# A change to a kernel

A Trainium2 kernel in raw Bass. Each change is traced through the code before it is run; then its result is given, and at the end why.

## The inputs

From the reference program:

~~~python
D_MODEL = 1024
BATCH = 1
SEQ = 1024
DEPTH = 1
PLE_DIM = 256
MLA_HEADS = 8
QK_NOPE = 64
QK_ROPE = 32
V_HEAD = 64
Q_LORA = 384
KV_LORA = 256
ROPE_THETA = 10000.0
Q_BLOCK = 128
SSM_WIDTH = 512
SSM_GROUP = 16
SSM_GROUPS = SSM_WIDTH // SSM_GROUP
SSM_STATE = 64
DT_MIN = 1e-3
DT_MAX = 1e-1
D_FF = 2816
LN_EPS = 1e-5
RMS_EPS = 1e-6
ALPHA = (2.0 * DEPTH) ** 0.25
BETA = (8.0 * DEPTH) ** -0.25
MLA_WIDTH = MLA_HEADS * V_HEAD
SPLIT_POINTS = (Q_LORA,
                Q_LORA + KV_LORA,
                Q_LORA + KV_LORA + QK_ROPE,
                Q_LORA + KV_LORA + QK_ROPE + SSM_WIDTH,
                Q_LORA + KV_LORA + QK_ROPE + SSM_WIDTH + D_MODEL)
IN_COLS = Q_LORA + KV_LORA + QK_ROPE + SSM_WIDTH + 2 * D_MODEL
_first_inputs = first_inputs
_narrow_inputs = first_inputs
CTX_LEN = 256
GRID_W = 64
N_MIXERS = 4
BRANCH_W = D_MODEL // 2
MIX_W = N_MIXERS * BRANCH_W
HEAD_DIM = 64
N_HEADS_A = BRANCH_W // HEAD_DIM
A_CONV = 4
RG_C = 8.0
B_CONV = 3
def setup_inputs(seed=0):
    out = dict(first_inputs(seed))
    for name, value in second_inputs(seed + 1).items():
        if name != "x":
            out[name + "_2"] = value
    return out
def setup_inputs(seed=0):
    import zlib
    import numpy as np
    out = dict(_drawn_inputs(seed))
    spreads = {}
    factors = {'ctx_2': 64.0,
     'c_ctx_2': 64.0,
     'mod_b_2': 8.0,
     'norm_g_2': 8.0,
     'a_wr_2': 64.0,
     'a_br_2': 64.0,
     'a_wi_2': 52.696,
     'a_bi_2': 64.0,
     'a_lam_2': 40.088,
     'b_conv_2': 3.737,
     'c_conv_2': 25.252,
     'c_ln_g_2': 200.0,
     'c_ln_b_2': 200.0,
     'c_pw_2': 7.765,
     'c_pw_b_2': 200.0,
     'd_w_2': 4.682,
     'd_b_2': 200.0,
     'd_scale_2': 31.169,
     'a_conv_2': 8.0}
    for name, (base, spread) in spreads.items():
        noise = np.random.default_rng([zlib.crc32(name.encode()), seed]).standard_normal(out[name].shape)
        drawn = base * np.exp(spread * noise) if base else spread * noise
        out[name] = __import__('jax').numpy.asarray(drawn.astype(out[name].dtype))
    for name, factor in factors.items():
        out[name] = (out[name] * factor).astype(out[name].dtype)
    return out
~~~

## The kernel

This version passes the check below. Parts that the changes do not touch are left out, as marked.

~~~python
import itertools
import numpy as np
import concourse.bass as bass
from concourse import mybir
from concourse.alu_op_type import AluOpType as ALU
F32 = mybir.dt.float32
F32R = mybir.dt.float32r
I32 = mybir.dt.int32
ACT = mybir.ActivationFunctionType
AX = mybir.AxisListType
ALPHA = 2.0 ** 0.25
LN_EPS = 1e-5
RMS_EPS = 1e-6
SCALE = (64 + 32) ** -0.5
MAGIC = 12582912.0
NRAW, NSPLIT, NHS, NTMP = 3, 5, 5, 5
KB = 1024
# ... lines 18 to 23 stand in the diff
        self.sem, self.step, self.n, self.at, self.strict = sem, step, 0, {}, False
    def inc(self, *event):
        self.n += self.step
        self.at[event] = self.n
        return self.sem, self.step
    def same(self, *event):
        self.at[event] = self.n
# ... lines 31 to 35 left out
    def wait_ge(self, *events):
        for sem, value in events:
            if value > self.seen.get(sem.name, 0):
                self.seen[sem.name] = value
                self.do.wait_ge(sem, value)
class Silent:
    def wait_ge(self, *a, **k):
        return self
# ... lines 44 to 48 left out
        self.n, self.at, self.ends, self.slot, self.before = n, 0, {}, {}, {}
    def resize(self, n):
        at = self.at % self.n
        self.at, self.n = at if at < n else 0, n
    def restart(self):
        self.at, self.ends = 0, {}
    def take(self, use, *ends):
        i = self.at % self.n
        self.at += 1
        self.slot[use], self.before[use] = i, self.ends.get(i, ())
        self.ends[i] = ends
        return i
    def free(self, use):
        return [sig(*event) for sig, *event in self.before.get(use, ())]
class Units:
    def __init__(self, kinds):
        self.kinds, self.taken, self.halved, self.left = kinds, 0, 0, set()
        self.limit = len(kinds)
    def take(self):
        self.taken += 1
        return self.taken - 1
# ... lines 70 to 86 left out
def half(h):
    return slice(512 * h, 512 * h + 512)
def group3(out, pairs, first=True, last=True):
    flat = [p for (lh, ll), (rh, rl) in pairs for p in ((lh, rh), (lh, rl), (ll, rh))]
    return [(out, l, r, first and i == 0, last and i == len(flat) - 1) for i, (l, r) in enumerate(flat)]
def group(out, pairs, first=True, last=True):
    return [(out, l, r, first and i == 0, last and i == len(pairs) - 1) for i, (l, r) in enumerate(pairs)]
def build(nc, t, plan):
# ... lines 95 to 100 left out
    mm = signal("matmul_done", 1)
    ac = signal("activation_done", 1)
    ve = signal("vector_done", 1)
    po = signal("pool_done", 1)
    w_hi = signal("weight_hi_done", 1)
    w_lo = signal("weight_lo_done", 1)
    def dma(name):
        return signal("dma_" + name, 16)
    def at(name, kb, shape, dt):
        return nc.alloc_sbuf_tensor_at(name, shape, dt, offset=base + int(kb * KB))
    def scratch(name, shape):
        return nc.dram_tensor(name, shape, F32).ap()
    PS = nc.alloc_psum_tensor("PS", [128, 8, 512], F32)
# ... lines 114 to 118 left out
    MOD = at("MOD", 54.5, [128, 24, 2], F32)
    COLB = at("COLB", 54.75, [128, 320], F32)
    X = at("X", 56, [128, 8, 1024], F32)
    XS = at("XS", 88, [128, 2, 8, 1024], F32R)
    XSf = at("XSf", 88, [128, 2, 8, 1024], F32)
    TMP = at("TMP", 192, [128, NTMP, 512], F32)
    HELD = at("HELD", 202, [128, 2, 512], F32)
    CVS = at("CVS", 206, [128, 8, 4], F32R)
    HS = at("HS", 152, [128, NHS, 2, 1024], F32R)
# ... lines 128 to 163 left out
    KF = at("KF", 156, [64, 1024], F32)
# ... lines 165 to 167 left out
    PT = at("PT", 160, [128, 2, 2, 8, 256], F32R)
# ... lines 169 to 172 left out
    GYB = at("GYB", 120, [128, 8, 1024], F32)
# ... lines 174 to 184 stand in the diff
    GG = at("GG", 72.25, [128, 1024], F32)
    YY = at("YY", 76.25, [128, 1024], F32)
    UU = at("UU", 80.25, [128, 1054], F32)
# ... lines 188 to 199 left out
    GC = COLB[:, 96:136].rearrange("p (a k) -> p a k", k=8)
    HST = COLB[:, 136:152].rearrange("p (c n) -> p c n", n=2)
    AB = COLB[:, 152:184]
    MC = COLB[:, 184:312].rearrange("p (g a b) -> p g a b", a=2, b=2)
    SHIFT, SC_, GATE = (MOD[:, 8 * j:8 * j + 8, :] for j in range(3))
# ... lines 205 to 209 left out
    banks, tmps, misc = Ring(7), Ring(NTMP), Ring(2)
    def col(name, j=0, n=1):
        o = t["coloff"][name] + j
        return COL[:, o:o + n]
    def blk(u, c, w=128):
        return WS[:, u % NSPLIT, 0, c:c + w], WS[:, u % NSPLIT, 1, c:c + w]
# ... lines 216 to 219 left out
    def bank(*use):
        return PS[:, banks.slot.get(use, 0), :]
    def tmp(*use):
        return TMP[:, tmps.slot.get(use, 0), :]
    def xs_pair(k, h):
        return XS[:, 0, k, half(h)], XS[:, 1, k, half(h)]
    def mh_pair(k, h):
# ... lines 227 to 233 stand in the diff
    def z_part(g8, par):
# ... lines 235 to 241 left out
    def hs_free(name, f):
        if f < NHS:
            return [mm("wo", 7, 1)] if name == "ln3" else []
        return [mm(name, "dn", next(g for g in range(5) if f - NHS in GROUPS[g]), 7, 1)]
    def stored(*use):
# ... lines 247 to 258 stand in the diff
    def cat_in(row, h):
        return stored(*cat_use(row, h))
    def tensor(e):
        d, w, side = e.do, Units(plan), iter(())
        def hook():
            next(side, None)
        def flush():
            for _ in side:
                pass
        def mms(items):
            for out, l, r, first, last in items:
                done = d.matmul(out, l, r, start=first, stop=last)
            return done
# ... lines 272 to 274 left out
            return done
# ... lines 276 to 290 stand in the diff
            mms(group3(bank(*use), [(blk(u, c + 128 * k), (x_hi[:, k, half(h)], x_lo[:, k, half(h)]))
                                    for k in range(n)])).then_inc(*mm.inc(*use))
        def square_sum(name, h, n, src, width=512):
# ... lines 294 to 299 left out
        def norm(name, h):
            mean, var = (name, "mean", h), (name, "var", h)
# ... lines 302 to 697 left out
        def merge():
# ... lines 699 to 709 left out
            for h in range(2):
# ... lines 711 to 714 left out
                if h == 0:
# ... lines 716 to 756 stand in the diff
                for u, (name, sig, end) in zip(us, names):
# ... lines 758 to 762 left out
        def gates(n, ct):
            for s in range(2):
                for q in range(2):
                    use = ("gt", ct, n, s, q)
# ... lines 767 to 778 stand in the diff
                plane(ct, ("zb", ac, "zb"))
                plane(ct, ("za", ac, "za"))
# ... lines 781 to 856 left out
        banks.ends[7] = ((ac, "mod", 5),)
# ... lines 858 to 870 left out
# ... lines 871 to 877 stand in the diff
        d, w, side = e.do, Units(plan), iter(())
        def act(out, x, f, bias=0.0, scale=1.0):
            return d.activation(out, x, f, bias=bias, scale=scale)
        def hook():
            next(side, None)
        def flush():
            for _ in side:
                pass
        def beside_product(h, beside=False):
            if h == 1 and not beside:
                flush()
            else:
                hook()
        def halves():
            while (n := w.next_half()) is not None:
                e.wait_ge(loaded(n))
                if w.before(n) >= 0:
                    e.wait_ge(mm("unit", w.before(n)))
                act(WS[:, n % NSPLIT, 0, :], raw(n), ACT.Copy).then_inc(*w_hi.inc(n))
        def release(*us):
            w.left.update(us)
            halves()
# ... lines 900 to 902 left out
        def squares_of(name, h, n, src, ready, width=512):
            for k in range(n):
                use = ("sq", name, h, k)
                tmps.take(use, (mm, *use))
                e.wait_ge(*ready(k), *tmps.free(use))
                act(tmp(*use)[:, 0:width], src(k), ACT.Square).then_inc(*ac.inc(*use))
        def root(name, h, end=None, width=512):
            use = ("rs", name, h)
            tmps.take(use, (ve, *(end or use)))
            e.wait_ge(ve("v", name, h))
            x = tmp(*use)[:, 0:width]
            act(x, x, ACT.Sqrt).then_inc(*ac.inc(*use))
        def norm(name, h, dead, to_xs=True):
            for k in range(8):
                if k == 4:
# ... lines 918 to 924 stand in the diff
            yield
            for k in range(8 if to_xs else 0):
                if k == 4:
                    yield
                e.wait_ge(ve(name, "y", k, h), mm(name, "var", 7, h))
# ... lines 930 to 934 left out
        def ffn(name, with_mod):
# ... lines 936 to 982 left out
            for m in range(8):
                hook()
# ... lines 985 to 990 stand in the diff
                i, h = LATENTS[n]
                e.wait_ge(mm("lat", i, h), mm("ln1", "dn", 4, 7, 1))
                act(LAT[:, i, half(h)], bank("lat", i, h), ACT.Copy).then_inc(*ac.inc("lat", i, h))
                if h:
                    release(us[i])
            def biased(h):
                for k in range(8):
                    x = X[:, k, half(h)]
                    e.wait_ge(ve("xs", "ln1", k, h), ac("xs", "ln1", k, h))
                    act(x, x, ACT.Identity, bias=col("ln1_b", k)).then_inc(*ac.inc("x1", k, h))
# ... lines 1001 to 1305 left out
        def merge():
# ... lines 1307 to 1311 left out
            for m in range(3, 8):
                hook()
# ... lines 1314 to 1374 stand in the diff
                for q, (dst, name) in enumerate(((RG, "a_br"), (GG, "a_bi"))):
# ... lines 1376 to 1390 left out
        def gate_rows(name, ct):
# ... lines 1392 to 1396 left out
                act(tmp(*use), bank(*use), ACT.Silu).then_inc(*ac.inc(*use))
# ... lines 1398 to 1429 stand in the diff
                    tmps.take(("bh", ct, h), (ve, "zbm", ct, h))
# ... lines 1431 to 1526 left out
        attention_rows()
# ... lines 1528 to 1534 stand in the diff
        d, w, side = e.do, Units(plan), iter(())
        x_at = {}
        def tt(out, a, b, op):
            return d.tensor_tensor(out, a, b, op)
        def ts(out, a, s1, s2, op0, op1=None):
            if op1 is None:
                return d.tensor_scalar(out, a, s1, None, op0)
            return d.tensor_scalar(out, a, s1, s2, op0, op1)
        def stt(out, a, s, b, op0, op1):
            return d.scalar_tensor_tensor(out=out, in0=a, scalar=s, in1=b, op0=op0, op1=op1)
        def scan(out, a, b, init):
            return d.tensor_tensor_scan(out, a, b, init, ALU.mult, ALU.add)
        def hook():
            next(side, None)
        def flush():
            for _ in side:
                pass
        def beside_product(h, beside=False):
            if h == 1 and not beside:
                flush()
            else:
                hook()
        def halves():
            while (n := w.next_half()) is not None:
                e.wait_ge(w_hi(n))
                tt(WS[:, n % NSPLIT, 1, :], raw(n), WS[:, n % NSPLIT, 0, :].bitcast(F32), ALU.subtract).then_inc(*w_lo.inc(n))
        def release(*us):
            w.left.update(us)
            halves()
        def low(out, x, x_hi):
            return tt(out, x, x_hi.bitcast(F32), ALU.subtract)
        def rstd(name, h, n, eps, var, out, width=512):
            x = tmp("rs", name, h)[:, 0:width]
            e.wait_ge(var, *tmps.free(("rs", name, h)))
            ts(x, bank_of(name, h)[:, 0:width], 1.0 / n, eps, ALU.mult, ALU.add).then_inc(*ve.inc("v", name, h))
            e.wait_ge(ac("rs", name, h))
# ... lines 1571 to 1584 stand in the diff
            ts(s, bank(name, "mean", h), 1.0 / 1024, None, ALU.mult).then_inc(*ve.inc(name, "mean", h))
            for k in range(8):
                if k == 4:
                    yield
                e.wait_ge(ve(name, "mean", h), ready(k, h))
# ... lines 1590 to 1594 left out
            def part(k):
                e.wait_ge(ac("xs", name, k, h))
                stt(XS[:, 1, k, half(h)], X[:, k, half(h)], col(name + "_b", k), XS[:, 0, k, half(h)].bitcast(F32),
                    ALU.add, ALU.subtract).then_inc(*ve.inc("xs", name, k, h))
            for k in range(8):
# ... lines 1600 to 1602 left out
                if to_xs:
                    scaled.then_inc(*ve.inc(name, "y", k, h))
                    if k % 4:
                        part(k - 1)
                    if k % 4 == 3:
# ... lines 1608 to 1615 stand in the diff
        def scale_x(name, hs=(0, 1)):
            j = 8 * LNS.index(name)
# ... lines 1618 to 1640 left out
            def x_now(k, h):
                return ve(name, "dn", 4, k, h)
# ... lines 1643 to 1735 left out
        def powers_of(name, out, src, dg, powers, part, shape, negative=False):
# ... lines 1737 to 2224 left out
        def merge():
            nonlocal side
            def x_now(k, h):
                return ve("wo", k, h)
# ... lines 2229 to 2242 left out
            for m in range(3, 8):
                hook()
                out_product(m, 1)
# ... lines 2246 to 2322 stand in the diff
                d.memset(v[:, b - a:b], 0.0).then_inc(*ve.inc("pad", name))
        def gates(n, ct):
# ... lines 2325 to 2335 left out
        def gate_rows(name, ct, ready, value):
            u = w.take()
            for h in range(2):
                s = tmp(name, ct, h)
                e.wait_ge(ac(name, ct, h), ready(h))
                tt(s, s, value(h), ALU.mult).then_inc(*ve.inc(name + "m", ct, h))
            release(u)
        def mixer():
# ... lines 2344 to 2358 stand in the diff
                        stt(x, VA[:, o + j:o + j + 1024], col("a_conv", 16 * n + 4 * j + ct), x, ALU.mult, ALU.add).then_inc(
# ... lines 2360 to 2362 left out
                for h in range(2):
# ... lines 2364 to 2370 stand in the diff
                        if j == 0:
                            e.wait_ge(ve("uu", ct, 0), ve("uu", ct, 1), *dv_free(0))
                            ts(cv, UU[:, 0:1024], col("c_conv", ct), None, ALU.mult).then_inc(*ve.inc("cv0", ct, j))
# ... lines 2374 to 2416 left out
                for h in range(2):
                    e.wait_ge(mm("dw", ct, h), *tmps.free(("dh", ct, h)))
                    ts(tmp("dh", ct, h), bank("dw", ct, h), col("d_b", ct), col("d_scale", ct), ALU.add, ALU.mult).then_inc(
# ... lines 2420 to 2422 left out
            for m in range(4):
# ... lines 2424 to 2430 stand in the diff
                    x = CV[:, k, half(h)]
                    e.wait_ge(ve("cm", h))
                    tt(x, x, HELD[:, h, :], ALU.subtract).then_inc(*ve.inc("cc", h, k))
# ... lines 2434 to 2528 left out
        attention()
# ... lines 2530 to 2538 stand in the diff
        d = e.do
        def tt(out, a, b, op):
            return d.tensor_tensor(out, a, b, op)
        for ct in range(4):
# ... lines 2543 to 2551 left out
            for q in range(ct + 1):
                width -= 1 << q
                src = me[:, 0:16 * cw].rearrange("p (r c) -> p r c", c=cw)
# ... lines 2555 to 2577 left out
    def sync(e):
# ... lines 2579 to 2726 left out
        loads(143)
# ... lines 2728 to 2754 stand in the diff
        for k in (0, 5, 6, 7):
            x_back(k)
        for m in range(4):
# ... lines 2758 to 2771 stand in the diff
            for k in (3, 7):
                e.wait_ge(ve("fin", k, h))
                d.dma_start(t["out"].rearrange("k p n -> p k n")[:, k - 3:k + 1, half(h)], X[:, k - 3:k + 1, half(h)]).then_inc(
# ... lines 2775 to 2784 left out
        banks.n = 7
# ... lines 2786 to 2833 left out
def pack(i):
# ... lines 2835 to 2862 left out
    w.append((np.concatenate([uk[k, m] for m in range(4) for k in range(2)], axis=1), "split"))
    w.append((np.concatenate([uv[0], uv[1]], axis=1), "split"))
    w += uq[2:] + wa
# ... lines 2866 to 2874 stand in the diff
    for ct in range(4):
        w += [(v[ct], "split") for v in (va, dv, cg, ca, bc, bv, bb, zb, za, zd)]
# ... lines 2877 to 2879 left out
    ab, d4, c4 = by_m(wo[:1024]), by_m(wo[1536:]), by_m(wo[1024:1536])
# ... lines 2881 to 2895 left out
    for ct in range(4):
# ... lines 2897 to 2908 left out
    off, at = {}, 0
# ... lines 2910 to 2955 left out
~~~

## The check

Each version is built for the chip and then run in the instruction-level simulator with its race detector on. The run must end, and the outputs must be finite and agree with the reference within bounds. A version can fail by a data race, a semaphore race, a deadlock, NaN or inf, wrong values, a read of memory that it has not written, or a refusal by the build. The simulator fills memory that was never written with NaN and refuses most reads of bytes that still belong to an earlier tile.

## Change 1, to the kernel above

~~~diff
--- before.py
+++ after.py
@@ -18,6 +18,8 @@
 LNS = ("ln1", "ln2", "ln3", "ln4")
 POOLW = (2, 4, 8, 16)
 LATENTS = ((1, 0), (2, 0), (0, 0), (3, 0), (4, 0), (1, 1), (2, 1), (0, 1), (5, 0), (3, 1), (4, 1), (5, 1))
+EMBED = [(m, 0) for m in range(8)] + [(m, 1) for m in (4, 5, 6, 7, 0, 1, 2, 3)]
+EMBED_UNITS = (0, "a", 1, 2, 3, 4, "b", 5, 6, 7)
 GROUPS = (range(0, 4), range(4, 8), range(8, 12), range(12, 17), range(17, 22))
 class Signal:
     def __init__(self, sem, step):
@@ -174,11 +176,10 @@
     MH = at("MH", 56, [128, 8, 1024], F32R)
     ML = at("ML", 152, [128, 8, 1024], F32R)
     XA = at("XA", 88, [128, 8, 1024], F32)
-    PE_F = at("PE_F", 152, [128, 2, 1024], F32)
-    PES = at("PES", 160, [128, 2, 2, 1024], F32R)
-    SQ, SQ2 = at("SQ", 154, [128, 3, 512], F32), at("SQ2", 176, [128, 5, 512], F32)
+    HSf = at("HSf", 152, [128, NHS, 2, 1024], F32)
+    SQ = [at(f"SQ{k}", 154 + 4 * k, [128, 512], F32) for k in range(8)]
     GW = at("GW", 188, [128, 5, 128], F32)
-    HX = at("HX", 152, [128, 2, 512], F32)
+    HX = at("HX", 184, [128, 2, 512], F32)
     VA = at("VA", 56, [128, 1030], F32)
     XC = [at(f"XC{n}", 60.25 + 4 * n, [128, 1024], F32) for n in range(2)]
     RG = at("RG", 68.25, [128, 1024], F32)
@@ -227,7 +228,7 @@
         return MH[:, k, half(h)], ML[:, k, half(h)]
     def squares(name, k, h):
         if name == "ln4":
-            return SQ[:, k, :] if k < 3 else SQ2[:, k - 3, :]
+            return SQ[k][:]
         return XSf[:, 0, k, half(h)]
     def stat(n):
         return [STAT[:, 8 * (n % 4) + j:8 * (n % 4) + j + 1] for j in range(4)]
@@ -247,12 +248,14 @@
         return dma(f"cat{tmps.slot.get(use, 0)}")("cat", *use)
     y_, sn_, hf_ = (scr[:, j, :] for j in (9, 11, 12))
     sine_in = {}
+    def pes(k, h):
+        return HS[:, 2 * k + h, 0, 0:512], HS[:, 2 * k + h, 1, 0:512]
     def va_free(ct):
-        return [ve("xc", 0, ct - 1), ve("xc", 1, ct - 1)] if ct else [dma("spill40")("x2"), ve("pad", "va")]
+        return [ve("xc", 0, ct - 1), ve("xc", 1, ct - 1)] if ct else [dma("spill40")("x2"), ve("hy", 1, 1)]
     def dv_free(ct):
-        return [mm("dw", ct - 1, 1)] if ct else [mm("ln4", "var", 7, 1), ve("ln4", "y", 7, 1)]
+        return [mm("dw", ct - 1, 1)] if ct else [mm("sq", "h", 1, 7), mm("pp", 3, 1)]
     def spilled():
-        return [dma(f"spill4{q}")("x2") for q in range(4)]
+        return [dma(f"spill4{q}")("x2") for q in range(4)] + [ve("hy", 7, 1)]
     def cat_use(row, h):
         name = ("za", "zb", "cp", "zd")[row // 4]
         return name, row % 4, h
@@ -276,15 +279,17 @@
         def release(u):
             w.left.add(u)
             mm.same("unit", u)
-        def product8(u, h, use, tag, pair=xs_pair, beside=False):
+        def product8(u, h, use, tag, pair=xs_pair, beside=False, within=False):
             if h == 1 and not beside:
                 flush()
             e.wait_ge(w_hi(u), w_lo(u), *banks.free(use))
             for k in range(8):
+                if within and k == 4:
+                    hook()
                 e.wait_ge(ac("xs", tag, k, h), ve("xs", tag, k, h))
                 done = mms(group3(bank(*use), [(blk(u, 128 * k), pair(k, h))], first=k == 0, last=k == 7))
             done.then_inc(*mm.inc(*use))
-            if h == 0 or beside:
+            if (h == 0 or beside) and within is False:
                 hook()
         def product(u, c, n, x_hi, x_lo, h, use, *ready):
             e.wait_ge(w_hi(u), w_lo(u), *banks.free(use), *ready)
@@ -716,41 +721,34 @@
                     side = norm("ln2", 0)
             flush()
             side = norm("ln2", 1)
+        def norm_h(h):
+            steps = norm("ln4", h)
+            for _ in range(3):
+                next(steps)
+                yield
+            square_sum("h", h, 8, lambda k: SQ[k][:])
+            yield
         def embed():
             nonlocal side
-            for m4 in range(2):
-                up_ = w.take()
-                for ms in (((0, 1, 2), (3,)), ((0,), (1, 2, 3)))[m4]:
-                    us = {m: w.take() for m in ms}
-                    for h in range(2):
-                        for m in ms:
-                            m_ = 4 * m4 + m
-                            use, use2 = ("pg", m_, h), ("pp", m_, h)
-                            banks.take(use, (ac, *use))
-                            product8(us[m], h, use, "ln3", beside=m4 == 1)
-                            banks.take(use2, (ve, *use2))
-                            product(up_, 256 * m, 2, PES[:, 0], PES[:, 1], h, use2, ac("pes", 1), ve("pes", 1))
-                            if m_ == 7 and h == 0:
-                                side = norm("ln4", 0)
-                            if h == 1:
-                                release(us[m])
-                                if m == 3:
-                                    release(up_)
-            flush()
-        def h_rows():
-            nonlocal side
-            square_sum("h", 0, 8, lambda k: tmp("sq", "h", 0, k))
-            side = norm("ln4", 1)
-            hook()
-            hook()
-            def rest(ln4):
-                for _ in ln4:
-                    pass
-                yield
-                square_sum("h", 1, 8, lambda k: tmp("sq", "h", 1, k))
-                yield
-                yield
-            side = rest(side)
+            first = {name: w.take() for name in EMBED_UNITS}
+            again = {name: w.take() for name in EMBED_UNITS[:5]}
+            for n, (m, h) in enumerate(EMBED):
+                us = first if n < 12 else again
+                up_ = us["ab"[m // 4]]
+                use, use2 = ("pg", m, h), ("pp", m, h)
+                if n == 8:
+                    flush()
+                    side = norm_h(0)
+                banks.take(use, (ac, *use))
+                product8(us[m], h, use, "ln3", beside=True, within=n in (0, 1, 2, 8, 9, 10, 12) or None)
+                if h == 1 or m < 4:
+                    release(us[m])
+                banks.take(use2, (ve, *use2))
+                e.wait_ge(w_hi(up_), w_lo(up_), ve("pes", 1, h), *banks.free(use2))
+                mms(group3(bank(*use2), [(blk(up_, 256 * (m % 4) + 128 * k), pes(k, h)) for k in range(2)])).then_inc(
+                    *mm.inc(*use2))
+                if n in (3, 11, 15):
+                    release(up_)
         def plane(ct, *names):
             us = [w.take() for _ in names]
             for h in range(2):
@@ -767,12 +765,35 @@
                     banks.take(use, (ac, *use))
                     e.wait_ge(dma("gw")(ct), ve("xc", n, ct), *banks.free(use))
                     mms([(bank(*use), GW[:, 2 * n + q, :], XC[n][:, half(s)], True, True)]).then_inc(*mm.inc(*use))
+        def first_planes():
+            steps = norm_h(1)
+            names = ("va", ac, "va"), ("dv", ac, "dv"), ("cg", ac, "cg"), ("ca", ve, "uu"), ("bc", ac, "bc")
+            us = [w.take() for _ in names]
+            for h in range(2):
+                for i, (u, (name, sig, end)) in enumerate(zip(us, names)):
+                    use = (name, 0, h)
+                    banks.take(use, (sig, end, 0, h))
+                    e.wait_ge(w_hi(u), w_lo(u), *banks.free(use))
+                    for k in range(8):
+                        if k == 4 and h == 0 and i < 2:
+                            next(steps)
+                        e.wait_ge(ac("xs", "h", k, h), ve("xs", "h", k, h))
+                        done = mms(group3(bank(*use), [(blk(u, 128 * k), xs_pair(k, h))], first=k == 0, last=k == 7))
+                    done.then_inc(*mm.inc(*use))
+                    if h:
+                        release(u)
+                    elif i in (1, 3):
+                        next(steps)
         def mixer():
             for ct in range(4):
-                plane(ct, ("va", ac, "va"), ("dv", ac, "dv"), ("cg", ac, "cg"))
-                plane(ct, ("ca", ve, "uu"))
+                if ct:
+                    plane(ct, ("va", ac, "va"), ("dv", ac, "dv"), ("cg", ac, "cg"))
+                    plane(ct, ("ca", ve, "uu"))
+                else:
+                    first_planes()
                 gates(0, ct)
-                plane(ct, ("bc", ac, "bc"))
+                if ct:
+                    plane(ct, ("bc", ac, "bc"))
                 plane(ct, ("bv", ve, "pb"))
                 gates(1, ct)
                 plane(ct, ("bb", ve, "bb"))
@@ -871,7 +892,6 @@
         merge()
         ffn("ln3", "ln2", False)
         embed()
-        h_rows()
         mixer()
         outputs()
     def scalar(e):
@@ -918,7 +938,7 @@
                     yield
                 e.wait_ge(ve(name, "c", k, h), dead)
                 if h == 1:
-                    e.wait_ge(mm(name, "var", 7, 0))
+                    e.wait_ge(mm("sq", "h", 0, 7) if name == "ln4" else mm(name, "var", 7, 0))
                 act(squares(name, k, h), X[:, k, half(h)], ACT.Square).then_inc(*ac.inc(name, "sq", k, h))
             yield
             root(name, h)
@@ -985,6 +1005,11 @@
                 drop(4, us, m)
             flush()
             side = norm(name, 1, mm(name, "up3", 21, 1))
+            if not with_mod:
+                for h in range(2):
+                    for k in range(2):
+                        e.wait_ge(dma("pe")("pe"))
+                        act(pes(k, h)[0], HSf[:, 2 * k + h, 1, 0:512], ACT.Copy).then_inc(*ac.inc("pes", k, h))
         def latents():
             us = {i: w.take() for i in (1, 2, 0, 3, 4, 5)}
             def copy(n):
@@ -1314,61 +1339,71 @@
                 release(us[m - 3])
             flush()
             side = norm("ln2", 1, mm("ya", 7, 1))
+        def h_part(k, h):
+            use = ("hp", h, k)
+            tmps.take(use, (ve, "xs", "h", k, h))
+            e.wait_ge(ve("hy", k, h))
+            act(XS[:, 0, k, half(h)], tmp(*use), ACT.Identity, bias=SHIFT[:, k, 0:1]).then_inc(*ac.inc("xs", "h", k, h))
+        def h_squares(h):
+            for k in range(8):
+                e.wait_ge(ve("ln4", "y0", k, h), mm("ln4", "var", 7, h))
+                act(SQ[k][:], X[:, k, half(h)], ACT.Square, bias=col("ln4_b", k)).then_inc(*ac.inc("sq", "h", h, k))
+        def biased(h):
+            for k in range(8):
+                x = X[:, k, half(h)]
+                e.wait_ge(ac("sq", "h", h, k))
+                act(x, x, ACT.Identity, bias=col("ln4_b", k)).then_inc(*ac.inc("ln4", "y", k, h))
         def embed():
             nonlocal side
-            for k in range(2):
-                e.wait_ge(dma("pe")("pe"), mm("ln3", "dn", 4, 7, 1))
-                act(PES[:, 0, k, :], PE_F[:, k, :], ACT.Copy).then_inc(*ac.inc("pes", k))
-            for m4 in range(2):
-                up_ = w.take()
+            first = {name: w.take() for name in EMBED_UNITS}
+            again = {name: w.take() for name in EMBED_UNITS[:5]}
+            halves()
+            def scale_x(h):
+                for k in range(8):
+                    x, j = X[:, k, half(h)], 8 * LNS.index("ln3") + k
+                    e.wait_ge(ac("xs", "ln3", k, h), ve("xs", "ln3", k, h), ve("ab"))
+                    act(x, x, ACT.Identity, bias=AB[:, j:j + 1], scale=ALPHA).then_inc(*ac.inc("sx", k, h))
+            def gate(n):
+                m, h = EMBED[n]
+                us, use = first if n < 12 else again, ("pg", m, h)
+                tmps.take(use, (ve, "pe", m, h))
+                e.wait_ge(mm(*use), *tmps.free(use))
+                act(tmp(*use), bank(*use), ACT.Sigmoid).then_inc(*ac.inc(*use))
+                if h == 1 or m < 4:
+                    w.left.add(us[m])
+                if n in (3, 11, 15):
+                    w.left.add(us["ab"[m // 4]])
                 halves()
-                for ms in (((0, 1, 2), (3,)), ((0,), (1, 2, 3)))[m4]:
-                    us = {m: w.take() for m in ms}
-                    for h in range(2):
-                        for m in ms:
-                            m_ = 4 * m4 + m
-                            use = ("pg", m_, h)
-                            beside_product(h, m4 == 1)
-                            tmps.take(use, (ve, "pe", m_, h))
-                            e.wait_ge(mm(*use), *tmps.free(use))
-                            act(tmp(*use), bank(*use), ACT.Sigmoid).then_inc(*ac.inc(*use))
-                            if m_ == 7 and h == 0:
-                                side = norm("ln4", 0, ve("pes", 1), to_xs=False)
-                            if h == 1:
-                                w.left.add(us[m])
-                                if m == 3:
-                                    w.left.add(up_)
-                                halves()
+            scale_x(0)
+            hook()
+            gate(0)
+            hook()
+            gate(1)
+            hook()
+            gate(2)
+            hook()
+            gate(3)
             flush()
-        def h_rows():
-            nonlocal side
-            def h_parts(h):
-                for k in range(8):
-                    use = ("hp", h, k)
-                    tmps.take(use, (ve, "xs", "h", k, h))
-                    e.wait_ge(ve("hy", k, h), mm("pp", 7, 1))
-                    act(XS[:, 0, k, half(h)], tmp(*use), ACT.Identity, bias=SHIFT[:, k, 0:1]).then_inc(*ac.inc("xs", "h", k, h))
-            def h_sum(h):
-                squares_of("h", h, 8, lambda k: X[:, k, half(h)], lambda k: [ve("ln4", "y", k, h)])
-            h_sum(0)
-            side = norm("ln4", 1, ve("pes", 1), to_xs=False)
+            scale_x(1)
+            for n in range(4, 8):
+                gate(n)
+            side = norm("ln4", 0, mm("ln3", "dn", 4, 7, 1), to_xs=False)
             hook()
+            gate(8)
+            hook()
+            gate(9)
+            hook()
+            gate(10)
+            h_squares(0)
+            gate(11)
+            biased(0)
             root("h", 0)
-            hook()
-            h_parts(0)
-            def rest(ln4):
-                for _ in ln4:
-                    pass
-                yield
-                h_sum(1)
-                yield
-                root("h", 1)
-                h_parts(1)
-                yield
-            side = rest(side)
-        def beside_plane(n):
-            for _ in range(n):
-                hook()
+            gate(12)
+            for n in (13, 14):
+                for k in range(4):
+                    h_part(4 * (n - 13) + k, 0)
+                gate(n)
+            gate(15)
             flush()
         def gates(n, ct):
             for s in range(2):
@@ -1398,32 +1433,60 @@
             release(u)
         def mixer():
             for ct in range(4):
-                us = [w.take() for _ in range(3)]
-                beside_plane(3)
-                for h in range(2):
+                us = [w.take() for _ in range(3 if ct else 5)]
+                def va_copy(h):
                     e.wait_ge(mm("va", ct, h), *va_free(ct))
                     act(VA[:, 3 + 512 * h:515 + 512 * h], bank("va", ct, h), ACT.Copy).then_inc(*ac.inc("va", ct, h))
-                    if h:
-                        release(us[0])
+                def dv_copy(h):
                     e.wait_ge(mm("dv", ct, h), *dv_free(ct))
                     act(DV[:, half(h)], bank("dv", ct, h), ACT.Copy).then_inc(*ac.inc("dv", ct, h))
-                    if h:
-                        release(us[1])
+                def cg_gate(h):
                     use = ("cg", ct, h)
                     tmps.take(use, (ve, "uu", ct, h))
                     e.wait_ge(mm(*use), *tmps.free(use))
                     act(tmp(*use), bank(*use), ACT.Sigmoid).then_inc(*ac.inc(*use))
-                    if h:
-                        release(us[2])
-                release(w.take())
-                gates(0, ct)
-                u = w.take()
-                for h in range(2):
+                def bc_copy(h):
                     use = ("bc", ct, h)
                     tmps.take(use, (ve, "pb", ct, h))
                     e.wait_ge(mm(*use), *tmps.free(use))
                     act(tmp(*use), bank(*use), ACT.Copy).then_inc(*ac.inc(*use))
-                release(u)
+                if ct:
+                    for h in range(2):
+                        va_copy(h)
+                        if h:
+                            release(us[0])
+                        dv_copy(h)
+                        if h:
+                            release(us[1])
+                        cg_gate(h)
+                        if h:
+                            release(us[2])
+                    release(w.take())
+                    gates(0, ct)
+                    u = w.take()
+                    for h in range(2):
+                        bc_copy(h)
+                    release(u)
+                else:
+                    ln4 = norm("ln4", 1, mm("ln3", "dn", 4, 7, 1), to_xs=False)
+                    for _ in range(3):
+                        next(ln4)
+                    h_squares(1)
+                    biased(1)
+                    root("h", 1)
+                    for k in range(8):
+                        h_part(k, 1)
+                        if k == 2:
+                            va_copy(0)
+                            dv_copy(0)
+                    cg_gate(0)
+                    bc_copy(0)
+                    va_copy(1)
+                    dv_copy(1)
+                    cg_gate(1)
+                    bc_copy(1)
+                    release(*us)
+                    gates(0, ct)
                 release(w.take())
                 gates(1, ct)
                 for h in range(2):
@@ -1528,7 +1591,6 @@
         merge()
         ffn("ln3", False)
         embed()
-        h_rows()
         mixer()
         outputs()
     def vector(e):
@@ -1571,14 +1633,14 @@
             d.reciprocal(out[:, 0:width], x).then_inc(*ve.inc("rs", name, h))
         def bank_of(name, h):
             return bank(name, "var", h) if name in LNS else bank("sq", name, h)
-        def norm_add(name, m, h, src, ready, held):
-            s = HELD[:, h, :]
-            if m == 1:
-                e.wait_ge(ready(0, h), ready(1, h), held)
-                tt(s, src[:, 0, half(h)], src[:, 1, half(h)], ALU.add).then_inc(*ve.inc(name, "sum", 1, h))
-            elif m > 1:
-                e.wait_ge(ready(m, h), ve(name, "sum", m - 1, h))
-                tt(s, s, src[:, m, half(h)], ALU.add).then_inc(*ve.inc(name, "sum", m, h))
+        def norm_add(name, i, h, src, ready, held, order=range(8)):
+            s, m = HELD[:, h, :], order[i]
+            if i == 1:
+                e.wait_ge(ready(order[0], h), ready(m, h), held)
+                tt(s, src[:, order[0], half(h)], src[:, m, half(h)], ALU.add).then_inc(*ve.inc(name, "sum", 1, h))
+            elif i > 1:
+                e.wait_ge(ready(m, h), ve(name, "sum", i - 1, h))
+                tt(s, s, src[:, m, half(h)], ALU.add).then_inc(*ve.inc(name, "sum", i, h))
         def norm(name, h, src, ready, to_xs=True):
             s = HELD[:, h, :]
             e.wait_ge(mm(name, "mean", h))
@@ -1608,8 +1670,6 @@
                         part(k)
                 else:
                     scaled.then_inc(*ve.inc(name, "y0", k, h))
-                    e.wait_ge(ve(name, "y0", k, h))
-                    ts(x, x, col(name + "_b", k), None, ALU.add).then_inc(*ve.inc(name, "y", k, h))
                 x_at[k, h] = (name, "y", k, h)
                 if k % 4 == 3:
                     yield
@@ -2246,77 +2306,74 @@
                 release(us[m - 3])
             flush()
             side = norm("ln2", 1, XA, x_now)
-        def embed():
-            nonlocal side
-            for k in range(2):
-                e.wait_ge(ac("pes", k))
-                low(PES[:, 1, k, :], PE_F[:, k, :], PES[:, 0, k, :]).then_inc(*ve.inc("pes", k))
-            def x_now(k, h):
-                return ve("pe", k, h)
-            summed = False
-            for m4 in range(2):
-                up_ = w.take()
-                halves()
-                for ms in (((0, 1, 2), (3,)), ((0,), (1, 2, 3)))[m4]:
-                    us = {m: w.take() for m in ms}
-                    for h in range(2):
-                        for m in ms:
-                            m_ = 4 * m4 + m
-                            beside_product(h, m4 == 1)
-                            if h == 1 and not summed:
-                                summed = True
-                                scale_x("ln3", (1,))
-                                for k in range(3):
-                                    norm_add("ln4", k, 0, X, x_now, ve("ln3", "y", 7, 0))
-                            s, x = tmp("pg", m_, h), X[:, m_, half(h)]
-                            e.wait_ge(ac("pg", m_, h), mm("pp", m_, h))
-                            tt(s, s, bank("pp", m_, h), ALU.mult).then_inc(*ve.inc("pp", m_, h))
-                            e.wait_ge(ve("pp", m_, h), ve(*x_at[m_, h]))
-                            tt(x, x, s, ALU.add).then_inc(*ve.inc("pe", m_, h))
-                            x_at[m_, h] = ("pe", m_, h)
-                            if summed:
-                                norm_add("ln4", m_, h, X, x_now, ve("ln3", "y", 7, h))
-                            if m_ == 7 and h == 0:
-                                side = norm("ln4", 0, X, x_now, to_xs=False)
-                            if h == 1:
-                                w.left.add(us[m])
-                                if m == 3:
-                                    w.left.add(up_)
-                                halves()
-            flush()
-            side = norm("ln4", 1, X, x_now, to_xs=False)
-        def h_rows():
-            nonlocal side
-            def part(k, h):
+        def h_rows(h):
+            def part(k):
                 e.wait_ge(ac("xs", "h", k, h))
                 stt(XS[:, 1, k, half(h)], tmp("hp", h, k), SHIFT[:, k, 0:1], XS[:, 0, k, half(h)].bitcast(F32),
                     ALU.add, ALU.subtract).then_inc(*ve.inc("xs", "h", k, h))
-            def h_parts(h):
-                for k in range(8):
-                    e.wait_ge(ve("gc", 1), ve("rs", "h", h), ve("ln4", "y", k, h), *tmps.free(("hp", h, k)))
-                    stt(tmp("hp", h, k), X[:, k, half(h)], GC[:, 0, k:k + 1], HX[:, h, :], ALU.mult, ALU.mult).then_inc(
-                        *ve.inc("hy", k, h))
-                    if k:
-                        part(k - 1, h)
-                part(7, h)
-            def h_rstd(h):
-                rstd("h", h, 1024, RMS_EPS, mm("sq", "h", h, 7), HX[:, h, :])
-            e.wait_ge(ac("pes", 1))
+            rstd("h", h, 1024, RMS_EPS, mm("sq", "h", h, 7), HX[:, h, :])
+            for k in range(8):
+                e.wait_ge(ve("gc", 1), ve("rs", "h", h), ac("ln4", "y", k, h), *tmps.free(("hp", h, k)))
+                stt(tmp("hp", h, k), X[:, k, half(h)], GC[:, 0, k:k + 1], HX[:, h, :], ALU.mult, ALU.mult).then_inc(
+                    *ve.inc("hy", k, h))
+                if k:
+                    part(k - 1)
+                if k % 4 == 3:
+                    yield
+            part(7)
+            yield
+        def embed():
+            nonlocal side
+            first = {name: w.take() for name in EMBED_UNITS}
+            again = {name: w.take() for name in EMBED_UNITS[:5]}
+            def low_rows(h):
+                for k in range(2):
+                    hi, lo = pes(k, h)
+                    e.wait_ge(ac("pes", k, h))
+                    low(lo, HSf[:, 2 * k + h, 1, 0:512], hi).then_inc(*ve.inc("pes", k, h))
+            def x_now(k, h):
+                return ve("pe", k, h)
+            def add(n):
+                m, h = EMBED[n]
+                us, s, x = first if n < 12 else again, tmp("pg", m, h), X[:, m, half(h)]
+                e.wait_ge(ac("pg", m, h), mm("pp", m, h))
+                tt(s, s, bank("pp", m, h), ALU.mult).then_inc(*ve.inc("pp", m, h))
+                e.wait_ge(ve("pp", m, h), ac("sx", m, h))
+                tt(x, x, s, ALU.add).then_inc(*ve.inc("pe", m, h))
+                norm_add("ln4", n % 8, h, X, x_now, ve("ln3", "y", 7, h), [k for k, g in EMBED if g == h])
+                if h == 1 or m < 4:
+                    w.left.add(us[m])
+                if n in (3, 11, 15):
+                    w.left.add(us["ab"[m // 4]])
+                halves()
+            halves()
+            low_rows(0)
             hook()
-            h_rstd(0)
             hook()
-            h_parts(0)
-            def rest(ln4):
-                for _ in ln4:
-                    pass
-                yield
-                yield
-                h_rstd(1)
-                h_parts(1)
-                yield
-            side = rest(side)
+            add(0)
+            hook()
+            hook()
+            add(1)
+            flush()
+            low_rows(1)
+            for n in range(2, 8):
+                add(n)
+            side = norm("ln4", 0, X, x_now, to_xs=False)
+            hook()
+            hook()
+            add(8)
+            add(9)
+            flush()
+            add(10)
+            add(11)
+            side = h_rows(0)
+            hook()
+            add(12)
+            flush()
+            for n in range(13, 16):
+                add(n)
         def begin():
-            for name, v, a, b, ready in (("va", VA, 3, 1030, [dma("spill40")("x2")]), ("uu", UU, 15, 1054, [dma("spill43")("x2")]),
+            for name, v, a, b, ready in (("va", VA, 3, 1030, va_free(0)), ("uu", UU, 15, 1054, spilled()),
                                          ("pb", PB, 1, 1026, dv_free(0))):
                 e.wait_ge(*ready)
                 d.memset(v[:, 0:a], 0.0).then_inc(*ve.inc("pad0", name))
@@ -2344,15 +2401,16 @@
             for ct in range(4):
                 us = [w.take() for _ in range(3)]
                 if ct == 0:
-                    for _ in range(3):
-                        hook()
-                    flush()
+                    for _ in norm("ln4", 1, X, lambda k, h: ve("pe", k, h), to_xs=False):
+                        pass
+                    for _ in h_rows(1):
+                        pass
                     begin()
-                for u in us:
-                    release(u)
+                else:
+                    release(*us)
                 for n in range(2):
                     o, x = 3 * n, XC[n][:]
-                    e.wait_ge(ac("va", ct, 1), *([ve("y2", ct - 1)] if ct else spilled()))
+                    e.wait_ge(ac("va", ct, 1), *([ve("y2", ct - 1)] if ct else spilled() + [ve("pad", "va")]))
                     ts(x, VA[:, o:o + 1024], col("a_conv", 16 * n + ct), None, ALU.mult).then_inc(*ve.inc("xc0", n, ct, 0))
                     for j in range(1, 4):
                         e.wait_ge(ve("xc0", n, ct, j - 1))
@@ -2364,7 +2422,7 @@
                     e.wait_ge(ac("cg", ct, h), mm("ca", ct, h), ve("cv", ct - 1) if ct else ve("pad", "uu"))
                     tt(UU[:, 15 + 512 * h:527 + 512 * h], tmp("cg", ct, h), bank("ca", ct, h), ALU.mult).then_inc(
                         *ve.inc("uu", ct, h))
-                release(u)
+                release(*us, u)
                 cv, taps = CV[:, ct, :], iter(range(31))
                 def convolve(n):
                     for j in itertools.islice(taps, n):
@@ -2424,7 +2482,7 @@
                 release(w.take())
         def c_norm():
             def c_mean(h):
-                e.wait_ge(mm("cm", h), ve("ln4", "y", 7, h))
+                e.wait_ge(mm("cm", h), ve("ln4", "y0", 7, h))
                 ts(HELD[:, h, :], bank("cm", h), 1.0 / 512, None, ALU.mult).then_inc(*ve.inc("cm", h))
             def c_center(h):
                 for k in range(4):
@@ -2530,9 +2588,7 @@
         attention_rows()
         merge()
         ffn("ln3", False, lambda: scale_x("ln2"), lambda h: ve("ln2", "y", 7, h))
-        scale_x("ln3", (0,))
         embed()
-        h_rows()
         mixer()
         outputs()
     def gpsimd(e):
@@ -2728,27 +2784,29 @@
         e.wait_ge(mm("ya", 7, 1), dma("spill_x")("x"))
         for q in range(4):
             d.dma_start(XA[:, 2 * q:2 * q + 2, :], DX[:, 2 * q:2 * q + 2, :]).then_inc(*dma(f"mx{q}").inc("x"))
-        loads(217)
-        e.wait_ge(mm("ln3", "dn", 4, 7, 1))
-        d.dma_start(PE_F[:], t["pT"].rearrange("k p n -> p k n")).then_inc(*dma("pe").inc("pe"))
-        loads(227)
+        loads(212)
+        e.wait_ge(mm("ln3", "dn", 4, 7, 0))
+        for h in range(2):
+            for k in range(2):
+                d.dma_start(HSf[:, 2 * k + h, 1, 0:512], t["pT"][k, :, half(h)]).then_inc(*dma("pe").inc("pe"))
+        loads(229)
         d.dma_start(CNT[:], t["cnt"].rearrange("p (a n) -> p a n", a=4)).then_inc(*dma("cnt").inc("cnt"))
         for ct in range(4):
             if ct:
                 e.wait_ge(mm("dw", ct - 1, 1))
             d.dma_start(GW[:], t["gw"][ct].rearrange("p (a n) -> p a n", a=5)).then_inc(*dma("gw").inc(ct))
             if ct == 0:
-                e.wait_ge(ve("ln4", "y", 7, 1), ac("xs", "h", 7, 1), ve("xs", "h", 7, 1))
-                for q in (0, 3, 1, 2):
+                for q in range(4):
+                    e.wait_ge(ac("ln4", "y", 2 * q + 1, 1))
                     d.dma_start(DX2[:, 2 * q:2 * q + 2, :], X[:, 2 * q:2 * q + 2, :]).then_inc(*dma(f"spill4{q}").inc("x2"))
             for row, name, n in ((4 + ct, "zbm", 7), (ct, "zam", 8), (12 + ct, "zdm", 9)):
-                loads(227 + 10 * ct + n)
+                loads(232 + 10 * ct + n)
                 for h in range(2):
                     store_cat(row, h, ve(name, ct, h))
-            loads(237 + 10 * ct)
+            loads(242 + 10 * ct)
         e.wait_ge(*[cat_in(row, h) for row in range(6) for h in range(2)], ve("bh", 3, 1), mm("dw", 3, 1), po("pl", 3))
         d.dma_start(RW[:], DC[0:6].rearrange("k p n -> p k n")).then_inc(*dma("rw").inc("rw"))
-        loads(270)
+        loads(275)
         e.wait_ge(*[cat_in(row, h) for row in (6, 7) for h in range(2)], mm("zc", 3, 1))
         d.dma_start(XSf[:, 1, 6:8, :], DC[6:8].rearrange("k p n -> p k n")).then_inc(*dma("rows0").inc("rows"))
         e.wait_ge(ve("cv", 3), ve("xc", 1, 3), ve("zam", 3, 1), *spilled())
@@ -2758,14 +2816,14 @@
             for h in range(2):
                 store_cat(8 + m, h, ve("cp", m, h))
             if m % 2:
-                loads(271 + m // 2)
-        loads(277)
+                loads(276 + m // 2)
+        loads(282)
         e.wait_ge(ve("cp", 3, 1))
         for k in (1, 2, 3, 4):
             x_back(k)
         e.wait_ge(*[cat_in(12 + k, h) for k in range(4) for h in range(2)], ac("xs", "ab", 5, 0), ve("xs", "ab", 5, 0))
         d.dma_start(ACf[:, 1], DC[12:16].rearrange("k p n -> p k n")).then_inc(*dma("sg").inc("sg"))
-        loads(281)
+        loads(286)
         e.wait_ge(*[cat_in(8 + k, h) for k in range(4) for h in range(2)], mm("ab", 4, 1))
         d.dma_start(XSf[:, 1, 0:4, :], DC[8:12].rearrange("k p n -> p k n")).then_inc(*dma("rows2").inc("rows"))
         for h in range(2):
@@ -2866,9 +2924,9 @@
     w += [(u, "split") for u in by_m(i["w_out"][0])]
     w += ffn_units(i["ffn2_w1"][0], i["ffn2_w3"][0], i["ffn2_w2"][0], [])
     pg, pp = by_m(i["ple_w_gate"][0]), by_m(i["ple_w_proj"][0])
-    for m4 in range(2):
-        w.append((np.concatenate([pp[4 * m4 + j] for j in range(4)], axis=1), "split"))
-        w += [(pg[4 * m4 + j], "split") for j in range(4)]
+    pp = [np.concatenate(pp[4 * j:4 * j + 4], axis=1) for j in range(2)]
+    first = [pg[0], pp[0], pg[1], pg[2], pg[3]]
+    w += [(u, "split") for u in first + [pg[4], pp[1], pg[5], pg[6], pg[7]] + first]
     w2 = i["w_in_2"][0]
     slot = [by_m(w2[:, 512 * j:512 * j + 512]) for j in range(11)]
     va, za, bb, bc, bv, zb, ca, cg, zc, dv, zd = slot
~~~

### Trace

Step 1, the diff in order.
- Constants: `EMBED`, 16 (m, h) pairs; `EMBED_UNITS`, 10 weight units.
- Memory: `SQ` becomes eight 2 KiB tiles at 154+4k; `HSf` views HS; `HX` moves to 184; `PE_F`, `PES`, `SQ2` go. `pes(k, h)` lies in HS slot 2k+h, columns 0:512. `va_free`, `dv_free`, `spilled` name new events.
- Tensor: `within` in `product8`; `norm_h`, `embed`, `first_planes` new; `h_rows` gone.
- Scalar: pes copies at the end of `ffn`; `scale_x`, `gate`, `h_squares`, `biased`, `h_part`; the first mixer trip is reordered.
- Vector: `norm_add` takes an order; "y" for ln4 moves to scalar; `embed` becomes `low_rows` and `add`.
- Sync: `loads` limits move, pe comes in four DMAs, spills wait on `ac("ln4","y")`. Packing: 15 embed units instead of 10.

Step 2, HS aliasing. HS slots are 8 KiB from 152. pes high halves sit at 152, 160, 168, 176 and low halves at 156, 164, 172, 180, 2 KiB each. SQ[k] sits at 154, 158, ..., 182, which are exactly the columns 512:1024. HX is 184 to 188, and GW begins at 188 and ends at 190.5. No overlap.

Step 3, is pe loaded over live rows? The DMA waits `mm("ln3", "dn", 4, 7, 0)` and writes only columns 0:512, the h=0 half. The loop order of the down products is left out, but h=1 reads the other half, and SQ waits `mm("ln3","dn",4,7,1)`. The four DMAs add 64 to one semaphore, and the reader waits for the last recorded value, 64. The Trainium skill says a shared DMA semaphore is unsafe for an intermediate count; here the full total is awaited, so it holds.

Step 4, weight slots on tensor. Call the first ten units e0..e9: e0=0, e1="a", e2=1, e3=2, e4=3, e5=4, e6="b", e7=5, e8=6, e9=7. With `NSPLIT` 5, e5 reuses e0's slot, e6 reuses e1's ("a"), e7 e2's, e8 e3's, e9 e4's. Tensor releases 0, 1, 2, 3 at n=0..3 and "a" at n=3, then 4..7 at n=8..11 and "b" at n=11. The reuse order is legal for tensor.

Step 5, who splits those units? Scalar's `halves` waits `loaded(n)` and `mm("unit", w.before(n))`, then writes the high half. Vector's waits `w_hi(n)` and writes the low half; both read `raw(n)`. `NRAW` is 3, so unit e(j) is loaded into the raw slot of e(j-3), and that load must follow vector's last read, `w_lo(e(j-3))`. The body of `next_half` is left out; its use with `w.left` shows that a unit is split once its slot's former unit has been left on that engine, in unit order.

Step 6, scalar's `embed` by hand. Its `side` is `norm("ln3", 1, ...)`. The segments of that generator are: squares 0..3; squares 4..7; `root`; xs 0..3; xs 4..7. The yields between them are at k==4, after the squares, after `root`, and at k==4 of the xs loop.
- `scale_x(0)`, hook (squares 0..3), `gate(0)`: leaves e0, splits e5.
- hook (squares 4..7), `gate(1)`: leaves e2. e6 needs e1 left, so nothing is split.
- hook (root), `gate(2)`: leaves e3, nothing is split.
- hook (xs 0..3), `gate(3)`: leaves e4 and, by `if n in (3, 11, 15)`, "a" = e1. Now e6, e7, e8, e9 are all eligible, and `halves()` loops over all four.
- only then `flush()`: xs 4..7 of ln3, h=1.

Step 7, vector's `embed` by hand. `low_rows(0)`, hook, hook, `add(0)` (leaves e0, writes `w_lo(e5)`), hook, hook, `add(1)` (leaves e2), `flush()`, `low_rows(1)`, then `add(2)`, `add(3)`. "a" is left at `add(3)`, so `w_lo(e6)` comes no earlier than that. The generator is `norm("ln3", 1, ...)` with `to_xs`, whose `part(k)` does `e.wait_ge(ac("xs", name, k, h))` for every k to 7. Some lines between the centring and `part` are left out, but whatever yields stand there, `flush()` exhausts the generator before `add(2)`.

Step 8, do these two orders meet? Scalar inside `gate(3)`:
- e6: raw slot of e3, whose low half is split from slots freed at the end of the ffn. Loaded.
- e7: raw slot of e4. Loaded likewise.
- e8: raw slot of e5; `w_lo(e5)` was written in `add(0)`. Loaded.
- e9: raw slot of e6; it needs `w_lo(e6)`, thus vector's `add(3)`.

Vector before `add(3)` must finish `flush()`, thus `ac("xs", "ln3", 4..7, 1)`. Scalar issues those in its own `flush()`, after `gate(3)` returns. Scalar waits for the load of e9, sync waits for `w_lo(e6)`, vector waits for xs 4, and xs 4 stands behind scalar's wait. That is a cycle.

Step 9, could something break it? Scalar has exactly four hooks before `gate(3)`, so the fifth segment cannot run sooner. `w.left` is per engine (`Units(plan)` in each), so scalar's leaving of "a" does not help vector. Vector's `flush` cannot be passed. Only a `next_half` that stops early, or a raw ring deeper than `NRAW`, would escape; neither is printed. The removed code also split several units in a row when its projection unit was left, but there both engines flushed the norm at the start of h=1, before that point, so vector could follow.

Step 10, does tensor reach this state? The mean and variance products run at k==4 of n=0, 1, 2. Bank uses through pp(3) are about ten on a ring of 8, and the reused ones belong to pg(0) and the mean, freed by `gate(0)` and vector's mean. So pg(3) and pp(3) finish, `gate(3)` starts, and the cycle is met on every schedule.

Step 11, remaining places. The rewrite of SQ for h=1 waits `mm("sq","h",0,7)`. `h_squares` waits `mm("ln4","var",7,h)` and "y0". `biased` waits the square that reads the same X. The spill waits on "y" 2q+1, scalar's last write of those rows, and VA, DV and UU are gated by "hy" and the spills. GW's load lies behind `loads(229)`, which runs into the units of the later embed steps and mixer, well past the ffn. None of these shows a fault.

Step 12, weighing. The memory moves look ordered. The one fault found is the cycle scalar `gate(3)`, load of e9, `w_lo("b")`, vector `flush`, `ac("xs","ln3",4,1)`. It does not depend on timing and comes before the later phases. The forecast is a deadlock early in `embed`; the doubt lies in the unseen `next_half`.

Verdict before the run: it deadlocks (chance of passing: 21 in 100).

### Result

The version deadlocked.

~~~text
DeadlockException: Deadlock detected!
simulate(): machine quiescent with 42 timeline(s) still parked — deadlock:
  core 0 I-13651: parked on SemWait { wait: SyncWait { sync_type: semaphore, id: 105, ant_name: Some("weight_lo_done"), wait_mode: sem_ge_imm, wait_value: Some(212), wait_reg: None }, receive_overhead_ns: 29 }
  core 0 I-19718: parked on SemWait { wait: SyncWait { sync_type: semaphore, id: 113, ant_name: Some("dma_unit2"), wait_mode: sem_ge_imm, wait_value: Some(1168), wait_reg: None }, receive_overhead_ns: 8 }
[cut]
~~~

## Trying a fix

Step 8 found it. `dma_unit2` at 1168 is 73 loads of 16, likely unit 218, e9; `weight_lo_done` at 212 is likely `w_lo` of e6, three units earlier. Scalar's `flush()` must precede `gate(3)`, as vector's precedes `add(3)`. The rest of the message is cut.

~~~diff
--- before.py
+++ after.py
@@ -1383,6 +1383,6 @@
             gate(2)
             hook()
+            flush()
             gate(3)
-            flush()
             scale_x(1)
             for n in range(4, 8):
~~~

With `flush()` first, vector can finish its norm after `add(1)` and reach `add(3)`; `gate(3)` signals its sigmoid before `halves()`, so `w_lo` of e6 can follow and e9 can load. The same bursts at `gate(11)` and `gate(15)` follow what vector awaits. No slot, count or space changes. The remaining risk is a later race or deadlock that this one hid, in the reordered first mixer trip or in left-out lines. Chance of passing: 77 in 100.

The patched version passed the check.

The run confirms that the cycle is gone; the version was not run on a chip. It does not confirm the unit numbers, which guess at left-out lines. The patch cures the fault, giving up `gate(3)` running ahead of xs 4..7. "Scalar's `flush()` must precede `gate(3)`" is too strong: only the wait for e9's load, in its `halves()`, has to follow those activations.

## Why change 1 failed

The rule comes from the code: each engine issues in program order, so a wait blocks whatever stands behind it. Before the change, the first projection unit was left at m 3 of h 1, after `beside_product` had flushed ln3's norm on both engines. On a chip the same semaphore waits could not be met: the Trainium skill's page "Debugging Trainium Hangs" lists unsatisfiable waits as a cause of hangs (not run).

The trace in hindsight. The forecast was right, by the right cause. Step 8 decided it, on the segment counts of steps 6 and 7. One clause of step 11 is loose, without bearing on the forecast: DV's own wait does not name "hy" and the spills; `dv_free(0)` names `mm("sq", "h", 1, 7)` and `mm("pp", 3, 1)`. The last sentence of step 9 is exact for the first projection unit only: with `m4 == 1`, `beside` is true and `beside_product` flushes nothing at h 1.

Steps 5 and 9 rested on the left-out body of `next_half`; the result agrees with both. Step 10's bank order rests on tensor's left-out `norm`, and step 3 on the left-out down-product loop. Step 11's other clearances agree with the patched version passing in the simulator, which shows nothing of a chip. No second fault was named, and none showed.

To carry over. When a change lets one call split several prefetched units, trace the raw ring back: if a unit's load needs another engine's read, check that this engine issues, ahead of its wait for that load, everything that the other engine waits for from it before that read.
